# A change to a kernel

A Trainium2 kernel in Tile for eight cores. Each change is traced through the code before it is run; then its result is given, and at the end why.

## The inputs

From the reference program:

~~~python
D_MODEL = 1024
BATCH = 1
SEQ = 256
DEPTH = 2
GRID_W = 64
N_FOURIER_GROUPS = 4
FOURIER_GROUP_DIM = D_MODEL // N_FOURIER_GROUPS
N_HEADS = 16
HEAD_DIM = D_MODEL // N_HEADS
WIN_H_MAX = 8
WIN_W = 16
D_FF_DENSE = 2816
N_EXPERTS = 8
TOP_K = 2
D_FF_EXPERT = 3584
MOE_BLOCK = 256
RMS_EPS = 1e-6
N_EVEN = (DEPTH + 1) // 2
N_ODD = DEPTH // 2
kernel_name = "hybrid_fnet_natten_moe_encoder"
_drawn_inputs = setup_float32
def setup_float32(seed: int = 0) -> dict:
    key = jax.random.key(0)
    ks = jax.random.split(key, 20)
    def w(k, shape, fan_in):
        return jax.random.normal(k, shape, jnp.float32) * (fan_in ** -0.5)
    return {
        "x": jax.random.normal(ks[0], (BATCH, SEQ, D_MODEL), jnp.float32),
        "norm_mix": 1.0 + 0.02 * jax.random.normal(ks[1], (DEPTH, D_MODEL), jnp.float32),
        "norm_ffn": 1.0 + 0.02 * jax.random.normal(ks[2], (DEPTH, D_MODEL), jnp.float32),
        "fourier_w_in": w(ks[3], (N_EVEN, D_MODEL, D_MODEL), D_MODEL),
        "fourier_w_out": w(ks[4], (N_EVEN, D_MODEL, D_MODEL), D_MODEL),
        "nat_w_qkv": w(ks[5], (N_ODD, D_MODEL, 3 * D_MODEL), D_MODEL),
        "nat_rpb": 0.1 * jax.random.normal(ks[6], (N_ODD, N_HEADS, 2 * WIN_H_MAX - 1, 2 * WIN_W - 1), jnp.float32),
        "nat_w_o": w(ks[7], (N_ODD, D_MODEL, D_MODEL), D_MODEL),
        "ffn_w_gate": w(ks[8], (N_EVEN, D_MODEL, D_FF_DENSE), D_MODEL),
        "ffn_w_up": w(ks[9], (N_EVEN, D_MODEL, D_FF_DENSE), D_MODEL),
        "ffn_w_down": w(ks[10], (N_EVEN, D_FF_DENSE, D_MODEL), D_FF_DENSE),
        "router_w": w(ks[11], (N_ODD, D_MODEL, N_EXPERTS), D_MODEL),
        "router_b": 0.01 * jax.random.normal(ks[12], (N_ODD, N_EXPERTS), jnp.float32),
        "expert_w_gate": w(ks[13], (N_ODD, N_EXPERTS, D_MODEL, D_FF_EXPERT), D_MODEL),
        "expert_w_up": w(ks[14], (N_ODD, N_EXPERTS, D_MODEL, D_FF_EXPERT), D_MODEL),
        "expert_w_down": w(ks[15], (N_ODD, N_EXPERTS, D_FF_EXPERT, D_MODEL), D_FF_EXPERT),
        "final_norm": 1.0 + 0.02 * jax.random.normal(ks[16], (D_MODEL,), jnp.float32),
    }
def setup_float32(seed=0):
    import zlib
    import numpy as np
    out = dict(_drawn_inputs(seed))
    spreads = {}
    factors = {'router_b': 4.34, 'final_norm': 2.865}
    for name, (base, spread) in spreads.items():
        noise = np.random.default_rng([zlib.crc32(name.encode()), seed]).standard_normal(out[name].shape)
        drawn = base * np.exp(spread * noise) if base else spread * noise
        out[name] = __import__('jax').numpy.asarray(drawn.astype(out[name].dtype))
    for name, factor in factors.items():
        out[name] = (out[name] * factor).astype(out[name].dtype)
    return out
def setup_inputs():
    return {k: jnp.asarray(v).astype(jnp.bfloat16) for k, v in setup_float32(0).items()}
~~~

## The kernel

This version passes the check below. Parts that the changes do not touch are left out, as marked.

~~~python
import ml_dtypes
import numpy as np
from contextlib import ExitStack
import concourse.bass as bass
from concourse import mybir
BF = mybir.dt.bfloat16
F32 = mybir.dt.float32
AF = mybir.ActivationFunctionType
ALU = mybir.AluOpType
AX = mybir.AxisListType
ET = mybir.EngineType
GROUPS = [list(range(8))]
EPS = 1e-6
NEG = -1.0e30
CAP = 96
SUB = 96
REST = 256 - CAP
NFT = 28
ALL = ("core_a", "core_b", "hbm")
def input_shard_spec():
    return {
        "fourier_w_in": (None, None, ALL),
        "fourier_w_out": (None, ("core_a", "core_b"), None),
        "nat_w_o": (None, ALL, None),
        "nat_rpb": (None, ALL, None, None),
        "ffn_w_gate": (None, None, ALL),
        "ffn_w_up": (None, None, ALL),
        "ffn_w_down": (None, ALL, None),
        "expert_w_gate": (None, ALL, None, None),
        "expert_w_up": (None, ALL, None, None),
        "expert_w_down": (None, ALL, None, None),
    }
C_ID, C_SG, C_G, C_U, C_M01, C_NEG, C_IOTA, C_F, C_T, C_Q, C_N = 0, 128, 130, 258, 386, 450, 514, 610, 738, 770, 898
def _consts():
    c = np.zeros((128, C_N), np.float32)
    p = np.arange(128)
    c[:, C_ID:C_ID + 128] = np.eye(128)
    half, t, q2, l = p // 64, (p // 32) % 2, (p // 16) % 2, p % 16
    q = half * 2 + q2
    c[:, C_G:C_G + 128] = (t[:, None] == t[None]) & (l[:, None] == l[None])
    c[:, C_U:C_U + 128] = p[:, None] < p[None]
# ... lines 42 to 48 left out
    c[:, C_IOTA:C_IOTA + SUB] = np.arange(SUB)[None]
    c[:, C_F:C_F + 128] = (p[:, None] // 64 == p[None] // 64) & (p[:, None] % 64 == 63 - p[None] % 64)
    c[p, C_T + t * 16 + l] = q == 0
    c[0:4, C_Q:C_Q + 128] = np.arange(4)[:, None] == q[None]
    return c.astype(ml_dtypes.bfloat16)
def _dft():
    k = np.arange(256)
    ang = 2.0 * np.pi * ((k[:, None] * k[None]) % 256) / 256.0
    co, si = np.cos(ang) / 16.0, np.sin(ang) / 16.0
    return np.concatenate([co[:, :128], si[:, :128]], 1).astype(ml_dtypes.bfloat16)
class Kern:
    def __init__(self, tc, ins, outs):
        self.tc, self.nc, self.ins, self.outs = tc, tc.nc, ins, outs
        self.gate = None
    def dep(self, inst, on):
        self.tc.add_manual_dep(getattr(inst, "ins", inst), getattr(on, "ins", on).name,
                               mybir.DependencyInfo(mybir.DependencyClass.Sync, mybir.DependencyReason.DATA),
                               reason="queue order")
    def load(self, out, in_, eng=None):
        d = (eng or self.nc.sync).dma_start(out=out, in_=in_)
        if self.gate is not None:
            self.dep(d, self.gate)
            self.gate = None
        return d
    def stream(self, n):
        for _ in range(n):
            if not self.todo:
                return
            kind, i, j = self.todo.pop(0)
            t = self.rg.tile([128, 2048], BF, name="ring", bufs=self.RB)
            if kind == "d":
                f0, f1 = self.dsp[i][j:j + 2]
                v = t[:, :(f1 - f0) * 256].rearrange("p (k f) -> p k f", f=256)
                src = self.ins["expert_w_down"][0, 0, f0 * 128:f1 * 128, i * 256:(i + 1) * 256]
            else:
                v = t[:].rearrange("p (k f) -> p k f", k=8)
                src = self.ins["expert_w_gate" if kind == "g" else "expert_w_up"][0, 0, :, i * 256:(i + 1) * 256]
            self.load(v, src.rearrange("(k p) f -> p k f", p=128))
            self.ch[kind, i, j] = v
    def warm(self, n, ps=None):
        if ps is None:
            ps = self.pp.tile([128, 512], F32, name="ps")
        for _ in range(n):
            self.nc.tensor.matmul(ps[:], self.wsrc[:, :128], self.wsrc[:], start=True, stop=True)
    def rstd(self, ssq_ap, name):
        nc = self.nc
        n = ssq_ap.shape[-1]
        ms = self.sm.tile([128, 2], F32, name="ms" + name)
        r = self.sm.tile([128, 2], F32, name="r" + name)
        nc.vector.tensor_scalar(ms[:, :n], ssq_ap, 1.0 / 1024.0, EPS, ALU.mult, ALU.add)
        if n == 1:
            nc.vector.memset(r[:, 1:2], 1.0)
        nc.gpsimd.tensor_tensor(r[:, :n], ms[:, :n], self.mhalf[:, :n], ALU.pow)
        return r
    def a2a_start(self, cc, sem, recv, part, half=None):
        src = part[:] if half is None else part[:, half]
        if half is None:
            src = src.rearrange("s h t f -> s (h t f)")
            dst = recv[:]
            nj = 8
        else:
            src = src.rearrange("s t f -> s (t f)")
            dst = recv[half * 64:(half + 1) * 64, :, :]
            nj = 4
        return cc.remote_dma_broadcast_einops(dst, src, remote_sem=sem,
                                              rearrange="R (S p) (j f) -> S (j p) R f", sizes={"j": nj})
    def residual(self, hsrc, ident):
        ps = [self.pp.tile([128, 512], F32, name="ps") for _ in range(2)]
        for a in range(2):
            self.nc.tensor.matmul(ps[a][:, :128], ident, hsrc[:, a * 128:(a + 1) * 128], start=True, stop=False)
        return ps
    def sum_recv(self, ps, recv):
        for a in range(2):
            for r in range(8):
                self.nc.tensor.matmul(ps[a][:, :128], self.cst[:, C_ID:C_ID + 128], recv[:, r, a * 128:(a + 1) * 128], start=False, stop=r == 7)
        return [ps[a][:, :128] for a in range(2)]
    def reduce_scatter(self, part, nwarm, hsrc=None, idn=None, mid=None):
        nc, tc = self.nc, self.tc
        if hsrc is None:
            hsrc, idn = self.h[:], self.identf[:]
        recv = self.xp.tile([128, 2176], BF, name="xch", bufs=3)[:, :2048].rearrange("p (r f) -> p r f", r=8)
        with tc.collective(replica_groups=GROUPS, shared_outs=[recv], sems=1) as cc:
            (sem,) = cc.sems
            inc = self.a2a_start(cc, sem, recv, part, 0)
            inc += self.a2a_start(cc, sem, recv, part, 1)
            cc.wait_inc(sem, inc, acquire=[recv])
        ps = self.residual(hsrc, idn)
        if mid is not None:
            mid()
        self.warm(nwarm)
        return self.sum_recv(ps, recv)
    def scale_sumsq(self, y, g, out, name):
        nc = self.nc
        sq = self.wk.tile([128, 256], BF, name="sq")
        ssq = self.sm.tile([128, 2], F32, name="ssq" + name)
        for a in range(2):
            hs = slice(a * 128, (a + 1) * 128)
            nc.vector.tensor_tensor(out[:, hs], y[a], g[:, hs], ALU.mult)
            nc.scalar.activation(sq[:, hs], y[a], AF.Square, accum_out=ssq[:, a:a + 1])
        return ssq
    def tok_sum(self, ssq):
        ps = self.pp.tile([128, 512], F32, name="ps")
        for a in range(2):
            self.nc.tensor.matmul(ps[:, :1], self.gf[:], ssq[:, a:a + 1], start=a == 0, stop=a == 1)
        return ps[:, :1]
    def keep(self, y):
        for a in range(2):
            self.nc.scalar.copy(self.h[:, a * 128:(a + 1) * 128], y[a])
    def norm_gather(self, y, g, name, nw):
        nc, tc = self.nc, self.tc
        hg = self.wk.tile([128, 256], BF, name="hg")
        ssq = self.scale_sumsq(y, g, hg, name)
        mine = self.xp.tile([128, 256], BF, name="mine", bufs=2)
        for hf in range(2):
            hs = slice(hf * 128, (hf + 1) * 128)
            ps = self.pp.tile([128, 128], BF, name="ps")
            nc.tensor.transpose(ps[:], hg[:, hs], self.cst[:, C_ID:C_ID + 128])
            nc.vector.tensor_copy(mine[:, hs], ps[:])
        self.keep(y)
        r = self.rstd(self.tok_sum(ssq), name)
        self.warm(3)
        pw = self.pp.tile([128, 512], F32, name="ps")
        nc.tensor.matmul(pw[0:1, :32], r[:, 0:1], self.tsel[:], start=True, stop=True)
        rrow = self.sm.tile([1, 2, 32], BF, name="rrow" + name)
        nc.vector.tensor_copy(rrow[:, 0, :], pw[0:1, :32])
        self.gate = nc.vector.tensor_tensor(rrow[:, 1, :], pw[0:1, :32], rrow[:, 0, :], ALU.subtract)
        ev = self.xp.tile([128, 2176], BF, name="xch", bufs=3)[:, :2048].rearrange("p (r f) -> p r f", r=8)
        rall = self.xp.tile([1, 8, 2, 32], BF, name="rall" + name)
        with tc.collective(replica_groups=GROUPS, shared_outs=[ev, rall[:]], sems=2, stream="gather") as cc:
            inc = cc.remote_dma_broadcast_einops(ev, mine[:], remote_sem=cc.sems[0], repeat="R p f -> S p R f")
            inc2 = cc.remote_dma_broadcast_einops(rall[:].rearrange("o r c f -> o r (c f)"), rrow[:].rearrange("o c f -> o (c f)"), remote_sem=cc.sems[1], repeat="R p f -> S p R f")
            self.rtrig = cc.last_trigger
            cc.wait_inc(cc.sems[0], inc, acquire=[ev])
# ... lines 182 to 184 left out
        def hT(k):
            q, a = k // 2, k % 2
            return e[:, a, q // 2, q % 2]
        return hT, rall
    def rbcast(self, rall):
        nc = self.nc
        ps = self.pp.tile([128, 512], F32, name="ps")
        for c in range(2):
            nc.tensor.matmul(ps[:, :256], self.ones1[:], rall[:, :, c, :].rearrange("o r (t p) -> o t r p", t=2), start=c == 0, stop=c == 1)
        rb = self.wk.tile([128, 256], F32, name="rbc")
        nc.scalar.copy(rb[:], ps[:, :256])
        return rb
    def evac(self, i, out, in_):
        if i % 2 == 0:
            return self.nc.vector.tensor_copy(out, in_)
        return self.nc.scalar.copy(out, in_)
    def silu_mul(self, out, g, u, shape):
        nc = self.nc
        th = self.wk.tile(shape, F32, name="th", bufs=2)
        nc.scalar.activation(th[:], g, AF.Tanh, scale=0.5)
        nc.vector.scalar_tensor_tensor(th[:], th[:], 1.0, g, ALU.add, ALU.mult)
        nc.vector.scalar_tensor_tensor(out, th[:], 0.5, u, ALU.mult, ALU.mult)
    def proj_partial(self, lhs, rhs, nk):
        nc = self.nc
        part = self.wk.tile([128, 2, 2, 512], BF, name="part", bufs=2)
        for k in range(nk):
            for n in range(2):
                for t in range(2):
                    nc.tensor.matmul(self.big[2 * n + t][:], lhs(k, t), rhs(k, n), start=k == 0, stop=k == nk - 1)
                    if k == nk - 1:
                        self.gate = self.evac(t, part[:, n, t, :], self.big[2 * n + t][:])
        return part
    def overflow(self, ex, pos, sel, gate, extra):
        nc, ins, cst = self.nc, self.ins, self.cst
        wk, pp = self.wk, self.pp
# ... lines 220 to 222 left out
        posb = self.sm.tile([128, 2, 2], F32, name="posb")
        sg = wk.tile([128, 2, 2, REST], BF, name="pr")
# ... lines 225 to 229 left out
        xs = wk.tile([128, 8, REST], BF, name="w4k")
# ... lines 231 to 236 left out
        GT = wk.tile([128, 2, 256], BF, name="pT")
# ... lines 238 to 242 left out
        z = wk.tile([128, 512], BF, name="u")
# ... lines 244 to 247 left out
        w = self.xp.tile([128, 2176], BF, name="xch", bufs=3)[:, :2048].rearrange("p (j k f) -> p j k f", j=2, k=8)
        wd = wk.tile([128, 1024], BF, name="w4kb")
        a = wk.tile([128, REST], BF, name="act")
        gu = pp.tile([128, 2, REST], F32, name="ps")
# ... lines 252 to 263 left out
        ys = self.xp.tile([128, 2176], BF, name="xch", bufs=3)[:, :2048].rearrange("p (j c f) -> p j c f", j=2, c=2)
# ... lines 265 to 273 left out
    def run(self):
        with ExitStack() as st:
            tc = self.tc
            st.enter_context(tc.manual_schedule(engines={ET.PE, ET.SP}))
            self.cp = st.enter_context(tc.sbuf_pool(name="cp", bufs=1))
            self.sm = st.enter_context(tc.sbuf_pool(name="sm", bufs=1))
            self.wk = st.enter_context(tc.sbuf_pool(name="wk", bufs=1))
            self.xp = st.enter_context(tc.sbuf_pool(name="xp", bufs=1))
            self.rg = st.enter_context(tc.sbuf_pool(name="rg", bufs=1))
            self.pp = st.enter_context(tc.tile_pool(name="pp", bufs=4, space=bass.MemoryType.PSUM))
            self.pa = st.enter_context(tc.tile_pool(name="pa", bufs=1, space=bass.MemoryType.PSUM))
            self.body()
    def ring(self):
        return self.rg.tile([128, 2048], BF, name="ring", bufs=self.RB)
    def body(self):
        tc, nc, ins, outs = self.tc, self.nc, self.ins, self.outs
        cp, sm, wk, xp, rg, pp, pa = self.cp, self.sm, self.wk, self.xp, self.rg, self.pp, self.pa
        self.RB = 31
        self.ch = {}
        self.dsp = [[0, 7, 14, 21, 28]] * 3 + [[0, 7, 14, 21, 25, 28]]
        self.todo = [(k, i, 0) for i in range(14) for k in "gu"] + [("d", i, j) for i in range(4) for j in range(len(self.dsp[i]) - 1)]
        x = ins["x"]
        c_dram = nc.inline_tensor(_consts(), "c_tab")
        cs_dram = nc.inline_tensor(_dft(), "cs_tab")
        r8 = np.arange(8)
        oh_np = np.concatenate([np.eye(8), (r8 % 2 == 0)[:, None], (r8 % 2 == 1)[:, None], np.zeros((8, 6))], 1)
        oh_dram = nc.inline_tensor(oh_np.astype(np.float32), "oh_tab")
        xt = self.ring()[:].rearrange("p (t f) -> p t f", t=2)
        self.cst = cst = cp.tile([128, C_N], BF, name="cst")
        gm0 = cp.tile([128, 8], BF, name="gm0")
        sc = nc.gpsimd
        self.load(xt[:, 0, :], x[0, 0:128, :])
        self.load(cst[:, :C_G], c_dram[:, :C_G])
        self.load(xt[:, 1, :], x[0, 128:256, :])
        self.load(gm0[:], ins["norm_mix"][0, :].rearrange("(p k) -> p k", p=128))
        rt = self.ring()
        win = rt[:, :1024].rearrange("p (k c) -> p k c", k=8)
        cs = rt[:, 1024:].rearrange("p (h t c) -> p h t c", h=2, t=2)
        self.load(win, ins["fourier_w_in"][0].rearrange("(p k) c -> p k c", p=128))
        self.load(cs[:, 0], cs_dram[:, :].rearrange("(t p) f -> p t f", p=128))
        pid = nc.sync.partition_id()
        oh = cp.tile([128, 16], F32, name="oh")
        self.load(oh[:], oh_dram[bass.ds(pid, 1), :].broadcast_to([128, 16]))
        wout = self.ring()[:].rearrange("p (k f) -> p k f", k=2)
        self.load(wout, ins["fourier_w_out"][0].rearrange("(k p) f -> p k f", p=128))
        self.load(cst[:, C_G:], c_dram[:, C_G:])
        hb = cp.tile([128, 256], BF, name="hb")
        graw = cp.tile([4, 4, 256], BF, name="graw")
        rawr = cp.tile([128, 2, 219], BF, name="rawr")
        rten = ins["nat_rpb"][0].tensor
        wr = cp.tile([128, 8, 8], BF, name="wr")
        rb = cp.tile([128, 8], BF, name="rb")
        small = []
        for hq in range(2):
            for t in range(2):
                b0 = hq * 64 + t * 32
                small.append((hb[b0:b0 + 32, :], x[0, bass.ds(pid * 16 + t * 128, 16), hq * 512:(hq + 1) * 512].rearrange("p (q f) -> q p f", q=2)))
        for r2 in range(2):
            small.append((rawr[r2 * 64:(r2 + 1) * 64, :, :], bass.AP(rten, (5 - r2) * 31 - 48, [[1, 64], [465, 2], [1, 219]])))
        self.load(graw[:, 0:3:2, :], ins["norm_ffn"].rearrange("n (q f) -> q n f", q=4), sc)
        self.load(graw[:, 1, :], ins["norm_mix"][1].rearrange("(q f) -> q f", q=4), sc)
        self.load(graw[:, 3, :], ins["final_norm"].rearrange("(q f) -> q f", q=4), sc)
        self.load(wr[:], ins["router_w"][0].rearrange("(k c) e -> c k e", c=128), sc)
        self.load(rb[:], ins["router_b"][0:1, :].broadcast_to([128, 8]), sc)
        gsrc = ins["ffn_w_gate"][0].rearrange("(k p) f -> p k f", p=128)
        usrc = ins["ffn_w_up"][0].rearrange("(k p) f -> p k f", p=128)
        dsrc = ins["ffn_w_down"][0]
        t0, t1, t2, t3, t4 = [self.ring() for _ in range(5)]
        gk, uk = [None] * 8, [None] * 8
        for tl, o, src, k0, k1, dst in ((t0, 0, gsrc, 0, 5, gk), (t1, 0, gsrc, 5, 8, gk), (t1, 1056, usrc, 0, 2, uk),
                                        (t2, 0, usrc, 2, 7, uk), (t3, 0, usrc, 7, 8, uk)):
            v = tl[:, o:o + (k1 - k0) * 352].rearrange("p (k f) -> p k f", f=352)
            self.load(v, src[:, k0:k1, :])
            for k in range(k0, k1):
                dst[k] = v[:, k - k0, :]
            for _ in range(2):
                if small:
                    self.load(*small.pop(0))
        wd = [t4[:, :1024], t4[:, 1024:], t3[:96, 352:1376]]
        def load_down():
            self.load(t4[:].rearrange("p (k f) -> p k f", k=2), dsrc[0:256, :].rearrange("(k p) f -> p k f", p=128))
            self.load(wd[2], dsrc[256:352, :])
        onesb = cp.tile([128, 128], BF, name="onesb")
        nc.gpsimd.memset(onesb[:], 1.0)
        self.wsrc = cp.tile([128, 512], BF, name="wsrc")
        nc.vector.memset(self.wsrc[:], 0.0)
        self.mhalf = cp.tile([128, 32], F32, name="mhalf")
        nc.vector.memset(self.mhalf[:], -0.5)
        self.ones1 = cp.tile([1, 128], BF, name="ones1")
        nc.vector.memset(self.ones1[:], 1.0)
        ident = cst[:, C_ID:C_ID + 128]
        self.big = big = [pa.tile([128, 512], F32, name=f"big{i}") for i in range(4)]
        gm0f = cp.tile([128, 8], F32, name="gm0f")
        nc.vector.tensor_copy(gm0f[:], gm0[:])
        ssx = sm.tile([128, 2], F32, name="ssx")
        xT = wk.tile([128, 8, 256], BF, name="w4k")
        sqx = wk.tile([128, 1024], BF, name="w4kb")
# ... lines 371 to 374 left out
        for k in range(8):
            ps = pp.tile([128, 2, 128], BF, name="ps")
# ... lines 377 to 379 left out
            if k % 2 == 0:
                nc.vector.tensor_scalar(xT[:, k, :], pv, gm0f[:, k:k + 1], None, ALU.mult)
            else:
                nc.scalar.activation(xT[:, k, :], pv, AF.Copy, scale=gm0f[:, k:k + 1])
        sgf = cp.tile([128, 1], F32, name="sgf")
        nc.vector.tensor_copy(sgf[:], cst[:, C_SG:C_SG + 1])
        nc.vector.tensor_scalar(cs[:, 1], cs[:, 0], sgf[:], None, ALU.mult)
        dtab = cp.tile([128, 2, 256], BF, name="dtab")
        nc.vector.tensor_scalar(dtab[:], cs[:, :, 0, :], oh[:, 8:9], None, ALU.mult)
        nc.vector.scalar_tensor_tensor(dtab[:], cs[:, :, 1, :], oh[:, 9:10], dtab[:], ALU.mult, ALU.add)
        u = wk.tile([128, 512], BF, name="u")[:, :256].rearrange("p (t f) -> p t f", t=2)
        for t in range(2):
            ps = pp.tile([128, 512], F32, name="ps")
            for k in range(8):
                nc.tensor.matmul(ps[:, :128], xT[:, k, t * 128:(t + 1) * 128], win[:, k, :], start=k == 0, stop=k == 7)
            nc.vector.tensor_scalar(u[:, t, :], ps[:, :128], r0[:, t:t + 1], None, ALU.mult)
        self.warm(2)
        ps = pp.tile([128, 512], F32, name="ps")
# ... lines 398 to 400 left out
        pq = wk.tile([128, 2, 2, 128], BF, name="pq")
        pv = ps[:].rearrange("p (h c x) -> p c h x", h=2, c=2)
        nc.vector.tensor_copy(pq[:, 0], pv[:, 0])
        nc.scalar.activation(pq[:, 1], pv[:, 1], AF.Copy, scale=-1.0)
        self.warm(2)
        fT = wk.tile([128, 2, 256], BF, name="fT")
        for l in range(2):
            ps = pp.tile([128, 512], F32, name="ps")
# ... lines 409 to 413 left out
        part = self.proj_partial(lambda k, t: fT[:, k, t * 128:(t + 1) * 128],
                                 lambda k, n: wout[:, k, n * 512:(n + 1) * 512], 2)
        self.h = h = cp.tile([128, 256], F32, name="h")
        self.stream(2)
        self.gf = gf = cp.tile([128, 128], F32, name="gf")
        nc.gpsimd.tensor_copy(gf[:], cst[:, C_G:C_G + 128])
        self.identf = identf = cp.tile([128, 128], F32, name="identf")
        nc.gpsimd.tensor_copy(identf[:], ident)
        self.tsel = cp.tile([128, 32], F32, name="tsel")
        nc.gpsimd.tensor_copy(self.tsel[:], cst[:, C_T:C_T + 32])
        gbt = cp.tile([128, 4, 256], BF, name="gbt")
        gb = [gbt[:, i, :] for i in range(4)]
        wrf = cp.tile([128, 8, 8], F32, name="wrf")
        raw = cp.tile([128, 2, 219], BF, name="raw")
        def setup():
            gps = [pp.tile([128, 512], F32, name="ps") for _ in range(2)]
            for i in range(2):
                nc.tensor.matmul(gps[i][:], cst[0:4, C_Q:C_Q + 128], graw[:, 2 * i:2 * i + 2, :].rearrange("q a f -> q (a f)"), start=True, stop=True)
                nc.scalar.copy(gbt[:, 2 * i:2 * i + 2, :], gps[i][:].rearrange("p (a f) -> p a f", a=2))
            nc.gpsimd.tensor_copy(wrf[:], wr[:])
            psr = pp.tile([128, 512], F32, name="ps")
            nc.tensor.matmul(psr[:, :438], cst[:, C_F:C_F + 128], rawr[:].rearrange("p a b -> p (a b)"), start=True, stop=True)
            nc.scalar.copy(raw[:].rearrange("p a b -> p (a b)"), psr[:, :438])
        y = self.reduce_scatter(part, 5, hb[:], ident, setup)
        wq2, wvo = self.ring(), self.ring()
        wq = [wq2[:, :1024].rearrange("p (k f) -> p k f", k=8), wq2[:, 1024:].rearrange("p (k f) -> p k f", k=8),
              wvo[:, :1024].rearrange("p (k f) -> p k f", k=8)]
        qsrc = ins["nat_w_qkv"][0]
        def ldq(j):
            self.load(wq[j], qsrc[:, bass.ds(pid * 128 + j * 1024, 128)].rearrange("(k p) f -> p k f", p=128))
        hT, rall = self.norm_gather(y, gb[0], "1", 7)
        bias = cp.tile([128, 2, 2, 256], BF, name="bias")
        for hd in range(2):
            for t in range(2):
                bv = bias[:, hd, t, :].rearrange("p (a k) -> p a k", a=4)
                rv = bass.AP(raw[:].tensor, raw[:, hd, :].offset + (2 - 2 * t) * 31, [raw[:].ap[0], [31, 4], [1, 64]])
                bi = nc.gpsimd.tensor_tensor(bv, rv, cst[:, C_M01:C_M01 + 64].unsqueeze(1).broadcast_to([128, 4, 64]), ALU.mult)
                self.dep(bi, self.rtrig)
                nc.gpsimd.tensor_tensor(bv, bv, cst[:, C_NEG:C_NEG + 64].unsqueeze(1).broadcast_to([128, 4, 64]), ALU.add)
        load_down()
        ldq(0)
        ldq(1)
        ldq(2)
        wo = wvo[:, 1024:]
        self.load(wo, ins["nat_w_o"][0])
        self.stream(2)
        act = wk.tile([128, 3, 256], BF, name="act")
        for f in range(3):
            m = 128 if f < 2 else 96
            pg = pp.tile([128, 512], F32, name="ps")
            pu = pp.tile([128, 512], F32, name="ps")
            for j, (pst, w) in enumerate(((pg, gk), (pu, uk))):
                for k in range(8):
                    nc.tensor.matmul(pst[:m, :256], w[k][:, f * 128:f * 128 + m], hT(k), start=k == 0, stop=k == 7)
                if f == 0 and j == 0:
                    rbc = self.rbcast(rall)
            gn = wk.tile([128, 256], F32, name="gn", bufs=2)
            th = wk.tile([128, 256], F32, name="th", bufs=2)
            un = wk.tile([128, 256], F32, name="un", bufs=2)
            nc.vector.tensor_tensor(gn[:m], pg[:m, :256], rbc[:m], ALU.mult)
            nc.scalar.activation(th[:m], gn[:m], AF.Tanh, scale=0.5)
            nc.vector.tensor_tensor(un[:m], pu[:m, :256], rbc[:m], ALU.mult)
            nc.vector.scalar_tensor_tensor(gn[:m], th[:m], 1.0, gn[:m], ALU.add, ALU.mult)
            nc.vector.scalar_tensor_tensor(act[:m, f, :], gn[:m], 0.5, un[:m], ALU.mult, ALU.mult)
        part = self.proj_partial(lambda k, t: act[:128 if k < 2 else 96, k, t * 128:(t + 1) * 128],
# ... lines 479 to 484 left out
        for j in range(2):
            ps = pp.tile([128, 512], F32, name="ps")
            for k in range(8):
                nc.tensor.matmul(ps[:, :256], wq[j][:, k, :], hT(k), start=k == 0, stop=k == 7)
            o = wk.tile([128, 256], BF, name=f"qk{j}")
# ... lines 490 to 493 left out
        v = wk.tile([128, 2, 128], BF, name="v")
        psv = pp.tile([128, 512], F32, name="ps")
        def vproj(k0):
            for k in range(k0, k0 + 4):
                nc.tensor.matmul(psv[:, :256], wq[2][:, k, :], hT(k), start=k == 0, stop=k == 7)
        vT = wk.tile([128, 256], BF, name="vT")
        vproj(0)
        s = wk.tile([128, 2, 2, 256], F32, name="w4kb")
        nmax = sm.tile([128, 2, 2], F32, name="nmax")
        ssum = sm.tile([128, 2, 2], F32, name="ssum")
        pr = wk.tile([128, 2, 2, 256], BF, name="pr")
        for hd in range(2):
            ps = pp.tile([128, 2, 256], F32, name="ps")
# ... lines 507 to 518 left out
        psv = pp.tile([128, 2, 128], BF, name="ps")
# ... lines 520 to 522 left out
        aT = wk.tile([128, 256], BF, name="aT")
        pT = wk.tile([128, 2, 2, 256], BF, name="pT")
        pst = []
        for hd in range(2):
# ... lines 527 to 529 left out
            ps = pp.tile([128, 2, 256], BF, name="ps")
# ... lines 531 to 538 left out
        for hd in range(2):
            po[hd] = pp.tile([128, 512], F32, name="ps")
# ... lines 541 to 544 left out
        part = self.proj_partial(lambda k, t: aT[:, t * 128:(t + 1) * 128],
                                 lambda k, n: wo[:, n * 512:(n + 1) * 512], 1)
        self.stream(3)
        y = self.reduce_scatter(part, 12)
        hf = wk.tile([128, 256], F32, name="hf")
        ssq = self.scale_sumsq(y, gb[2], hf, "3")
        hfT = wk.tile([128, 2, 128], F32, name="hfT")
        for a in range(2):
            ps = pp.tile([128, 128], F32, name="ps")
# ... lines 554 to 556 left out
        ps = pp.tile([128, 512], F32, name="ps")
        for a in range(2):
            for q in range(4):
                w0 = (q // 2) * 64 + (q % 2) * 16
                nc.tensor.matmul(ps[:48, :8], hfT[:, a, w0:w0 + 48], wrf[:, 2 * q + a, :], start=a == 0 and q == 0, stop=a == 1 and q == 3)
        pay = xp.tile([128, 256], BF, name="pay")
        nc.scalar.activation(pay[:], hf[:], AF.Copy, scale=r[:, 0:1])
        self.keep(y)
        lg = sm.tile([64, 8], F32, name="lg")
        plg = xp.tile([64, 16], BF, name="plg")
        nc.gpsimd.memset(plg[:], 0.0)
        nc.vector.scalar_tensor_tensor(lg[:48], ps[:48, :8], r[:48, 0:1], rb[:48], ALU.mult, ALU.add)
        nc.vector.tensor_copy(plg[:48, 0:8], lg[:48])
        self.gate = nc.vector.tensor_tensor(plg[:48, 8:16], lg[:48], plg[:48, 0:8], ALU.subtract)
        evt = xp.tile([128, 2176], BF, name="xch", bufs=3)
        ev = evt[:, :2048].rearrange("p (j f) -> p j f", j=8)
        lall = xp.tile([128, 4, 16], BF, name="lall")
        with tc.collective(replica_groups=GROUPS, shared_outs=[ev, lall[:]], sems=2, stream="gather") as cc:
            inc2 = cc.remote_dma_broadcast_einops(lall[:], plg[:], remote_sem=cc.sems[1], repeat="R (j p) f -> S (R p) j f", sizes={"j": 4})
            inc = cc.remote_dma_broadcast_einops(ev, pay[:], remote_sem=cc.sems[0], repeat="R (j p) f -> S (R p) j f", sizes={"j": 8})
            cc.wait_inc(cc.sems[1], inc2, acquire=[lall[:]])
            cc.wait_inc(cc.sems[0], inc, acquire=[ev])
        self.stream(len(self.todo) - 4)
        self.warm(12)
        ex = ev.rearrange("p (h t q) f -> p t h q f", h=2, t=2)
        L = sm.tile([128, 2, 8], F32, name="L")
        nc.vector.tensor_tensor(L[:], lall[:, 0:4:2, 0:8], lall[:, 0:4:2, 8:16], ALU.add)
        m8 = sm.tile([128, 2, 8], F32, name="m8")
        lo8 = sm.tile([128, 2, 8], F32, name="lo8")
        lo = sm.tile([128, 2], F32, name="lo")
        sel = sm.tile([128, 2], F32, name="sel")
        selb = sm.tile([128, 2], BF, name="selb")
        for t in range(2):
            nc.vector.max(m8[:, t, :], L[:, t, :])
        nc.vector.tensor_tensor(lo8[:], L[:], oh[:, 0:8].unsqueeze(1).broadcast_to([128, 2, 8]), ALU.mult)
        nc.vector.tensor_reduce(lo[:], lo8[:], AX.X, ALU.add)
        nc.vector.tensor_tensor(selb[:], lo[:], m8[:, :, 1], ALU.is_ge)
        ps = pp.tile([128, 512], F32, name="ps")
        nc.tensor.matmul(ps[:, 0:1], cst[:, C_U:C_U + 128], selb[:, 0:1], start=True, stop=True)
        nc.tensor.matmul(ps[:, 1:2], cst[:, C_U:C_U + 128], selb[:, 1:2], start=True, stop=False)
        nc.tensor.matmul(ps[:, 1:2], onesb[:], selb[:, 0:1], start=False, stop=True)
        for t in range(2):
            nc.tensor.matmul(ps[:, 2:3], onesb[:], selb[:, t:t + 1], start=t == 0, stop=t == 1)
        nc.vector.tensor_tensor(sel[:], lo[:], m8[:, :, 1], ALU.is_ge)
        pos = sm.tile([128, 2], F32, name="pos")
        nc.scalar.copy(pos[:], ps[:, :2])
        posp = ps
        cnt = sm.tile([1, 1], mybir.dt.int32, name="cnt")
        nc.vector.tensor_copy(cnt[:], ps[0:1, 2:3])
        S = wk.tile([128, 2, CAP], BF, name="S")
        for t in range(2):
            nc.vector.tensor_scalar(S[:, t, :], cst[:, C_IOTA:C_IOTA + CAP], posp[:, t:t + 1], sel[:, t:t + 1], ALU.is_equal, ALU.mult)
        xs = wk.tile([128, 8, CAP], BF, name="xs")
        for kk in range(2):
            ps = pp.tile([128, 4, CAP], F32, name="ps")
# ... lines 612 to 618 left out
        d = sm.tile([128, 2, 2], F32, name="d")
        nc.vector.tensor_tensor(d[:, 0, :], lo[:], m8[:, :, 0], ALU.subtract)
        nc.vector.tensor_tensor(d[:, 1, :], m8[:, :, 1], m8[:, :, 0], ALU.subtract)
        nc.scalar.activation(d[:], d[:], AF.Exp)
        nc.vector.tensor_scalar(d[:, 1, :], d[:, 1, :], 1.0, None, ALU.add)
        nc.vector.reciprocal(d[:, 1, :], d[:, 1, :])
        gate = sm.tile([128, 2], F32, name="gate")
        nc.vector.tensor_tensor(gate[:], d[:, 0, :], d[:, 1, :], ALU.mult)
        nc.vector.tensor_tensor(gate[:], gate[:], sel[:], ALU.mult)
        GS = wk.tile([128, 2, CAP], BF, name="GS")
        for t in range(2):
            nc.vector.tensor_scalar(GS[:, t, :], cst[:, C_IOTA:C_IOTA + CAP], pos[:, t:t + 1], gate[:, t:t + 1], ALU.is_equal, ALU.mult)
        extra = wk.tile([128, 2, 2, 512], BF, name="part", bufs=2)
        nc.gpsimd.memset(extra[:], 0.0)
        ncnt = nc.values_load(cnt[0:1, 0:1], engines=[ET.PE, ET.Activation, ET.DVE, ET.Pool, ET.SP], min_val=0, max_val=256)
        aall = wk.tile([128, NFT, CAP], BF, name="aall")
        GT = wk.tile([128, 256], BF, name="GT")
        for i in range(14):
            pgu = pp.tile([128, 2, 2, CAP], F32, name="ps")
# ... lines 638 to 642 left out
            if i == 1:
                ps = pp.tile([128, 2, 128], BF, name="ps")
# ... lines 645 to 651 left out
        part = wk.tile([128, 2, 2, 512], BF, name="part", bufs=2)
        yT = wk.tile([128, 4, 2, CAP], BF, name="yT")
        ys = wk.tile([128, 4, 256], BF, name="ys")
        recv = xp.tile([128, 2176], BF, name="xch", bufs=3)[:, :2048].rearrange("p (r f) -> p r f", r=8)
        def down(cb):
            pss = [pp.tile([128, 512], F32, name="ps") for _ in range(2)]
            for j in range(4):
                for c in range(2):
                    for f in range(7):
                        nc.tensor.matmul(pss[c][:, :CAP], self.ch["d", cb, j][:, f, c * 128:(c + 1) * 128], aall[:, j * 7 + f, :],
                                         start=j == 0 and f == 0, stop=j == 3 and f == 6)
            if cb == 0:
                for c in range(3):
                    prime(c)
            for c in range(2):
                self.evac(c, yT[:, cb, c, :], pss[c][:, :CAP])
        def down_rows(cb, after):
            ps = pp.tile([128, 512], F32, name="ps")
            d = self.dsp[cb]
            for j in range(len(d) - 1):
                for f in range(d[j], d[j + 1]):
                    nc.tensor.matmul(ps[:CAP, :256], aall[:, f, :], self.ch["d", cb, j][:, f - d[j], :], start=f == 0, stop=f == NFT - 1)
                if after:
                    after.pop(0)()
            for c in range(2):
                self.evac(c, ys[:CAP, cb, c * 128:(c + 1) * 128], ps[:CAP, c * 128:(c + 1) * 128])
        def flip(cb):
            ps = pp.tile([128, 2, 128], BF, name="ps")
            for c in range(2):
                nc.tensor.transpose(ps[:CAP, c, :], yT[:, cb, c, :], ident)
            self.evac(cb, ys[:CAP, cb, :], ps[:CAP].rearrange("p a b -> p (a b)"))
        def prime(cb):
            nc.tensor.matmul(big[cb][:].rearrange("p (t f) -> p t f", t=2), ident,
                             extra[:, cb // 2, :, (cb % 2) * 256:(cb % 2) * 256 + 256], start=True, stop=False)
        def comb(cb):
            for t in range(2):
                nc.tensor.matmul(big[cb][:, t * 256:(t + 1) * 256], GT[:CAP, t * 128:(t + 1) * 128], ys[:CAP, cb, :], start=False, stop=t == 1)
            for t in range(2):
                self.evac(t, part[:, cb // 2, t, (cb % 2) * 256:(cb % 2) * 256 + 256], big[cb][:, t * 256:(t + 1) * 256])
        sems = [None, None]
        with tc.collective(replica_groups=GROUPS, shared_outs=[recv], sems=2) as cc:
# ... lines 693 to 699 left out
            comb(1)
            incs.append(self.a2a_start(cc, cc.sems[0], recv, part, 0))
            down_rows(3, [lambda: flip(2), lambda: comb(2), lambda: prime(3)])
            self.warm(3, big[0])
            comb(3)
            self.warm(2, big[0])
            incs.append(self.a2a_start(cc, cc.sems[1], recv, part, 1))
            for hq in range(2):
                cc.wait_inc(cc.sems[hq], incs[hq], acquire=[recv[hq * 64:(hq + 1) * 64]])
        ps = self.residual(h[:], identf[:])
        self.warm(5)
        y = self.sum_recv(ps, recv)
        on = xp.tile([128, 256], BF, name="on")
        ssq = self.scale_sumsq(y, gb[3], on, "4")
        r = self.rstd(self.tok_sum(ssq), "4")
        ov = xp.tile([128, 2176], BF, name="xch", bufs=3)[:, :2048].rearrange("p (r f) -> p r f", r=8)
        rt = xp.tile([128, 8, 2], F32, name="rt")
        with tc.collective(replica_groups=GROUPS, shared_outs=[ov, rt[:]], sems=3, stream="gather") as cc:
            incs = [cc.remote_dma_broadcast_einops(ov[:, 4 * hq:4 * hq + 4, :], on[hq * 64:(hq + 1) * 64, :], remote_sem=cc.sems[hq],
                                                   repeat="R (j p) f -> S (R p) j f", sizes={"j": 4}) for hq in range(2)]
            inc2 = cc.remote_dma_broadcast_einops(rt[:], r[:], remote_sem=cc.sems[2], repeat="R (j p) f -> S (R p) j f", sizes={"j": 8})
            cc.wait_inc(cc.sems[0], incs[0], acquire=[ov[:, 0:4, :]])
            cc.wait_inc(cc.sems[2], inc2, acquire=[rt[:]])
            cc.wait_inc(cc.sems[1], incs[1], acquire=[ov[:, 4:8, :]])
        oview = ov.rearrange("p (h t q) f -> p h t (q f)", h=2, t=2)
        os_ = wk.tile([128, 2, 2, 512], BF, name="w4kb")
        for hq in range(2):
            for t in range(2):
                nc.vector.tensor_scalar(os_[:, hq, t, :], oview[:, hq, t], rt[:, 2 * t, 0:1], None, ALU.mult)
            (nc.sync if hq == 0 else nc.scalar).dma_start(
                out=outs[0][0, :, hq * 512:(hq + 1) * 512].rearrange("(t p) f -> p t f", p=128), in_=os_[:, hq])
def kernel(tc, ins, outs):
    Kern(tc, ins, outs).run()
~~~

## The check

Each version is built for the chip and then run in the instruction-level simulator with its race detector on. The run must end, and the outputs must be finite and agree with the reference within bounds. A version can fail by a data race, a semaphore race, a deadlock, NaN or inf, wrong values, a read of memory that it has not written, or a refusal by the build. The simulator fills memory that was never written with NaN and refuses most reads of bytes that still belong to an earlier tile. Tile gives a tile its slot at its first write; tiles of one tag take their slots in the order in which the code first writes them, while other ready work may be reordered; a deadlock over slots is found when the kernel is built.

## Change 1, to the kernel above

~~~diff
--- before.py
+++ after.py
@@ -60,6 +60,7 @@
     def __init__(self, tc, ins, outs):
         self.tc, self.nc, self.ins, self.outs = tc, tc.nc, ins, outs
         self.gate = None
+        self.half = None
     def dep(self, inst, on):
         self.tc.add_manual_dep(getattr(inst, "ins", inst), getattr(on, "ins", on).name,
                                mybir.DependencyInfo(mybir.DependencyClass.Sync, mybir.DependencyReason.DATA),
@@ -71,20 +72,26 @@
             self.gate = None
         return d
     def stream(self, n):
-        for _ in range(n):
-            if not self.todo:
-                return
-            kind, i, j = self.todo.pop(0)
-            t = self.rg.tile([128, 2048], BF, name="ring", bufs=self.RB)
+        while n > 0 and self.todo:
+            kind, i, j = self.todo[0]
             if kind == "d":
                 f0, f1 = self.dsp[i][j:j + 2]
-                v = t[:, :(f1 - f0) * 256].rearrange("p (k f) -> p k f", f=256)
-                src = self.ins["expert_w_down"][0, 0, f0 * 128:f1 * 128, i * 256:(i + 1) * 256]
+                src = self.ins["expert_w_down"][0, 0, f0 * 128:f1 * 128, i * 256:(i + 1) * 256].rearrange("(k p) f -> p k f", p=128)
+                nk = f1 - f0
             else:
-                v = t[:].rearrange("p (k f) -> p k f", k=8)
-                src = self.ins["expert_w_gate" if kind == "g" else "expert_w_up"][0, 0, :, i * 256:(i + 1) * 256]
-            self.load(v, src.rearrange("(k p) f -> p k f", p=128))
-            self.ch[kind, i, j] = v
+                src = self.ins["expert_w_gate" if kind == "g" else "expert_w_up"][0, 0, :, i * 256:(i + 1) * 256].rearrange("(k p) f -> p k f", p=128)
+                nk = 8
+            if self.half is None:
+                self.ch[kind, i, j] = self.ring()[:, :nk * 256].rearrange("p (k f) -> p k f", f=256)
+                k0 = 0
+            else:
+                k0 = self.half
+            k1 = k0 + nk // 2 if n == 0.5 and k0 == 0 else nk
+            self.load(self.ch[kind, i, j][:, k0:k1], src[:, k0:k1])
+            self.half = None if k1 == nk else k1
+            n -= (k1 - k0) / nk
+            if k1 == nk:
+                self.todo.pop(0)
     def warm(self, n, ps=None):
         if ps is None:
             ps = self.pp.tile([128, 512], F32, name="ps")
@@ -98,7 +105,7 @@
         nc.vector.tensor_scalar(ms[:, :n], ssq_ap, 1.0 / 1024.0, EPS, ALU.mult, ALU.add)
         if n == 1:
             nc.vector.memset(r[:, 1:2], 1.0)
-        nc.gpsimd.tensor_tensor(r[:, :n], ms[:, :n], self.mhalf[:, :n], ALU.pow)
+        self.powi = nc.gpsimd.tensor_tensor(r[:, :n], ms[:, :n], self.mhalf[:, :n], ALU.pow)
         return r
     def a2a_start(self, cc, sem, recv, part, half=None):
         src = part[:] if half is None else part[:, half]
@@ -171,7 +178,8 @@
         nc.tensor.matmul(pw[0:1, :32], r[:, 0:1], self.tsel[:], start=True, stop=True)
         rrow = self.sm.tile([1, 2, 32], BF, name="rrow" + name)
         nc.vector.tensor_copy(rrow[:, 0, :], pw[0:1, :32])
-        self.gate = nc.vector.tensor_tensor(rrow[:, 1, :], pw[0:1, :32], rrow[:, 0, :], ALU.subtract)
+        self.gate = self.powi
+        nc.vector.tensor_tensor(rrow[:, 1, :], pw[0:1, :32], rrow[:, 0, :], ALU.subtract)
         ev = self.xp.tile([128, 2176], BF, name="xch", bufs=3)[:, :2048].rearrange("p (r f) -> p r f", r=8)
         rall = self.xp.tile([1, 8, 2, 32], BF, name="rall" + name)
         with tc.collective(replica_groups=GROUPS, shared_outs=[ev, rall[:]], sems=2, stream="gather") as cc:
@@ -311,17 +319,18 @@
         cs = rt[:, 1024:].rearrange("p (h t c) -> p h t c", h=2, t=2)
         self.load(win, ins["fourier_w_in"][0].rearrange("(p k) c -> p k c", p=128))
         self.load(cs[:, 0], cs_dram[:, :].rearrange("(t p) f -> p t f", p=128))
+        wout = self.ring()[:].rearrange("p (k f) -> p k f", k=2)
+        self.load(wout, ins["fourier_w_out"][0].rearrange("(k p) f -> p k f", p=128))
         pid = nc.sync.partition_id()
         oh = cp.tile([128, 16], F32, name="oh")
         self.load(oh[:], oh_dram[bass.ds(pid, 1), :].broadcast_to([128, 16]))
-        wout = self.ring()[:].rearrange("p (k f) -> p k f", k=2)
-        self.load(wout, ins["fourier_w_out"][0].rearrange("(k p) f -> p k f", p=128))
         self.load(cst[:, C_G:], c_dram[:, C_G:])
         hb = cp.tile([128, 256], BF, name="hb")
-        graw = cp.tile([4, 4, 256], BF, name="graw")
-        rawr = cp.tile([128, 2, 219], BF, name="rawr")
+        rt3 = self.ring()
+        graw = rt3[:4, :1024].rearrange("p (a f) -> p a f", a=4)
+        rawr = cp.tile([128, 2, 256], BF, name="rawr")
         rten = ins["nat_rpb"][0].tensor
-        wr = cp.tile([128, 8, 8], BF, name="wr")
+        wr = rt3[:8, 1024:]
         rb = cp.tile([128, 8], BF, name="rb")
         small = []
         for hq in range(2):
@@ -329,11 +338,11 @@
                 b0 = hq * 64 + t * 32
                 small.append((hb[b0:b0 + 32, :], x[0, bass.ds(pid * 16 + t * 128, 16), hq * 512:(hq + 1) * 512].rearrange("p (q f) -> q p f", q=2)))
         for r2 in range(2):
-            small.append((rawr[r2 * 64:(r2 + 1) * 64, :, :], bass.AP(rten, (5 - r2) * 31 - 48, [[1, 64], [465, 2], [1, 219]])))
+            small.append((rawr[r2 * 64:(r2 + 1) * 64, :, :], bass.AP(rten, (5 - r2) * 31 - 48, [[1, 64], [465, 2], [1, 256]])))
         self.load(graw[:, 0:3:2, :], ins["norm_ffn"].rearrange("n (q f) -> q n f", q=4), sc)
         self.load(graw[:, 1, :], ins["norm_mix"][1].rearrange("(q f) -> q f", q=4), sc)
         self.load(graw[:, 3, :], ins["final_norm"].rearrange("(q f) -> q f", q=4), sc)
-        self.load(wr[:], ins["router_w"][0].rearrange("(k c) e -> c k e", c=128), sc)
+        self.load(wr, ins["router_w"][0].rearrange("(k c) e -> k (c e)", c=128), sc)
         self.load(rb[:], ins["router_b"][0:1, :].broadcast_to([128, 8]), sc)
         gsrc = ins["ffn_w_gate"][0].rearrange("(k p) f -> p k f", p=128)
         usrc = ins["ffn_w_up"][0].rearrange("(k p) f -> p k f", p=128)
@@ -349,6 +358,7 @@
             for _ in range(2):
                 if small:
                     self.load(*small.pop(0))
+        self.stream(0.5)
         wd = [t4[:, :1024], t4[:, 1024:], t3[:96, 352:1376]]
         def load_down():
             self.load(t4[:].rearrange("p (k f) -> p k f", k=2), dsrc[0:256, :].rearrange("(k p) f -> p k f", p=128))
@@ -430,9 +440,12 @@
             for i in range(2):
                 nc.tensor.matmul(gps[i][:], cst[0:4, C_Q:C_Q + 128], graw[:, 2 * i:2 * i + 2, :].rearrange("q a f -> q (a f)"), start=True, stop=True)
                 nc.scalar.copy(gbt[:, 2 * i:2 * i + 2, :], gps[i][:].rearrange("p (a f) -> p a f", a=2))
-            nc.gpsimd.tensor_copy(wrf[:], wr[:])
+            psw = pp.tile([128, 8, 8], BF, name="ps")
+            for e in range(8):
+                nc.tensor.transpose(psw[:, e, :], wr.rearrange("k (c e) -> k e c", e=8)[:, e, :], cst[:8, C_ID:C_ID + 8])
+            nc.scalar.copy(wrf[:], psw[:].rearrange("p e k -> p k e"))
             psr = pp.tile([128, 512], F32, name="ps")
-            nc.tensor.matmul(psr[:, :438], cst[:, C_F:C_F + 128], rawr[:].rearrange("p a b -> p (a b)"), start=True, stop=True)
+            nc.tensor.matmul(psr[:, :438].rearrange("p (a b) -> p a b", a=2), cst[:, C_F:C_F + 128], rawr[:, :, :219], start=True, stop=True)
             nc.scalar.copy(raw[:].rearrange("p a b -> p (a b)"), psr[:, :438])
         y = self.reduce_scatter(part, 5, hb[:], ident, setup)
         wq2, wvo = self.ring(), self.ring()
@@ -576,7 +589,7 @@
             inc = cc.remote_dma_broadcast_einops(ev, pay[:], remote_sem=cc.sems[0], repeat="R (j p) f -> S (R p) j f", sizes={"j": 8})
             cc.wait_inc(cc.sems[1], inc2, acquire=[lall[:]])
             cc.wait_inc(cc.sems[0], inc, acquire=[ev])
-        self.stream(len(self.todo) - 4)
+        self.stream(len(self.todo) - 4 - (0.5 if self.half else 0))
         self.warm(12)
         ex = ev.rearrange("p (h t q) f -> p t h q f", h=2, t=2)
         L = sm.tile([128, 2, 8], F32, name="L")
@@ -725,8 +738,10 @@
         os_ = wk.tile([128, 2, 2, 512], BF, name="w4kb")
         for hq in range(2):
             for t in range(2):
-                nc.vector.tensor_scalar(os_[:, hq, t, :], oview[:, hq, t], rt[:, 2 * t, 0:1], None, ALU.mult)
-            (nc.sync if hq == 0 else nc.scalar).dma_start(
-                out=outs[0][0, :, hq * 512:(hq + 1) * 512].rearrange("(t p) f -> p t f", p=128), in_=os_[:, hq])
+                if t == 0:
+                    nc.vector.tensor_scalar(os_[:, hq, t, :], oview[:, hq, t], rt[:, 2 * t, 0:1], None, ALU.mult)
+                else:
+                    nc.scalar.activation(os_[:, hq, t, :], oview[:, hq, t], AF.Copy, scale=rt[:, 2 * t, 0:1])
+                (nc.sync if t == 0 else nc.scalar).dma_start(out=outs[0][0, t * 128:(t + 1) * 128, hq * 512:(hq + 1) * 512], in_=os_[:, hq, t])
 def kernel(tc, ins, outs):
     Kern(tc, ins, outs).run()
~~~

### Trace

1. The diff in order.
 - `__init__`: adds `self.half = None`.
 - `stream`: may load half a chunk; touches ring tiles, `self.ch`, `self.todo`.
 - `rstd`: keeps the pow instruction in `self.powi`.
 - `norm_gather`: the gate is now the pow, not the subtract.
 - Loads: `wout` goes before `oh`; `graw` and `wr` move into a ring tile `rt3`; `rawr` rows grow from 219 to 256.
 - Router load: rows `k (c e)` on 8 partitions.
 - `self.stream(0.5)` after the gate/up loads.
 - `setup`: eight PE transposes into a bf16 `ps` tile, a copy to `wrf`, and a sliced `rawr` operand.
 - Late `stream`: count corrected by 0.5.
 - Output: t=1 scaled on ScalarE, four DMAs.

2. Does the fractional stream skip or repeat rows? `todo` has 28 + 4+4+4+5 = 45 items. `stream(0.5)`: item g0, `half` None, `k0=0`, `k1 = 0 + 8//2 = 4`; rows 0:4 load, `half=4`, n=0, g0 stays in `todo`. `stream(2)`: `k0=4`, `k1=8`, n=1.5, pop; u0 whole, n=0.5; g1 rows 0:4, `half=4`, n=0. Every later integer call before the late call starts with a half and ends with a half. Quotients are 0.5 and 1.0, exact, so `n == 0.5` compares safely.

3. The late call: with `half=4` and `len(todo)=L`, n = L-4.5. The pending half takes 0.5 and one pop, leaving n = L-5 whole items and 4 items in `todo`, with `half` None. That equals the old remainder, so later integer calls (left out) see whole items. Could a "d" chunk of 7 be split as 3/7 and leave a ragged float? It would need `n == 0.5` at `k0==0`; the pending half belongs to an early g/u chunk, and after it n is an integer. No "d" chunk is split.

4. The chunk views: `self.ring()[:, :nk*256]` arranged with f=256 gives [128, nk, 256], as before for both kinds. The second half is written through the same stored view `self.ch[kind, i, j][:, k0:k1]`, so the expert matmuls read 8 written rows under the old name.

5. Does one more ring tile deadlock SP? First-write order: xt, rt, wout, rt3, t0 to t3, g0, u0, g1, then t4, wq2, wvo and the other chunks. `t4` is first written in `load_down`, long before 31 tiles exist. Total is 11 + 45 = 56 tiles on 31 slots. By the end of the late stream 52 are written, so 21 slots must be reused: 11 early tiles plus 10 chunks (i=0 to 4). Formerly 51 written, 20 reused: 10 early plus 10 chunks. `rt3` is last read in `setup`, far earlier, so the extra tile supplies its own slot. Taken in rotation, tile 51 waits for tile 20, which is chunk 9 (u4), already issued on SP. PE needs nothing later on SP to finish u4. The wait runs forward.

6. `rt3` bytes: `graw` is partitions 0:4, columns 0:1024; `wr` is partitions 0:8, columns 1024:2048. Three gpsimd loads fill all four `graw` rows and one fills `wr`. The regions are disjoint and nothing unwritten is read.

7. `wr` values: row k holds element (c, e) at c*8+e, from router row k*128+c. `wr.rearrange("k (c e) -> k e c", e=8)[:, e, :]` is [8, 128] with step 8. Transposed against `cst[:8, C_ID:C_ID+8]`, an 8x8 identity, it gives [128, 8] with out[c, k] = W[k*128+c, e]. The copy with `p e k -> p k e` writes `wrf[c, k, e]`, which is what `wrf[:, 2*q+a, :]` expects; bf16 moves are exact.

8. Is the bf16 transpose output legal? The Trainium skill states that a 2-byte transpose writes pairs as 4-byte words, correct when runs are unit step, even and 4-byte aligned. Each run is 8 elements starting at e*16 bytes, so each lands in place. The skill also says it clears the bank's bits; `psw` has its own bank, and the open `residual` groups sit in other banks. ScalarE may read bf16 PSUM and writes SBUF.

9. PSUM slots in `setup`: `residual` holds 2 of 4 `ps` slots, `gps` takes 2. `psw` waits for the copy out of `gps[0]`, `psr` for that of `gps[1]`, `warm` for `psw`'s copy. Each copy depends only on matmuls ahead of the waiter in PE order, so no cycle forms.

10. `rawr` bounds: the local table has 2*15*31 = 930 elements. For r2=0 the offset is 155-48 = 107 and the highest index is 107+63+465+255 = 890. For r2=1 the range is 76 to 859. Both fit. Both halves of 64 partitions are written; the loop drains all 6 `small` entries in its first 3 trips. The matmul reads `[:, :, :219]` into a 2x219 view of the same 438 columns. In SBUF `rawr` gains 148 bytes and `cp` loses `graw` and `wr`, 2048 + 128.

11. Gate: does losing the subtract as gate uncover data? `self.gate` only orders the next queue load, after the first `norm_gather` `load_down`, which writes `t4` and `t3`. It reads nothing from `rrow`; the transfer of `rrow` still depends on the subtract through its own bytes. The pow precedes the load in program order, and `self.powi` is set by the `rstd` call a few lines above. `norm_gather` has three unseen lines after its wait; nothing rests on them.

12. `wout` before `oh`: neither reads the other, and `pid` is still defined before `oh` and `small` use it.

13. Output: `oview[:, hq, t]` is [128, 512]; `AF.Copy` with a [128,1] fp32 `scale` multiplies each token by `rt[:, 2*t, 0:1]`, as VectorE did. `rt` and both halves of `ov` are acquired by waits before these reads, and tile dependencies carry that to ScalarE. The four DMAs cover token rows t*128 to t*128+128 and 512 columns by hq: disjoint and complete. Each reads only its own quarter of `os_`; VectorE and ScalarE write separate quarters.

14. No place led to a failure. The riskiest new access is the half-loaded ring chunk carried across calls; it is closed by `k0 = self.half` with the pop only at `k1 == nk`, plus the 0.5 correction in the late call. The router transpose comes next, closed by the `p e k -> p k e` copy. The forecast is that the version passes.

Verdict before the run: it passes the check (chance of passing: 88 in 100).

### Result

The version passed the check.

## Why change 1 passed

A near version deadlocked:

~~~text
concourse.bass_interp.DeadlockException: Deadlock detected!
Tile ring_889 (needed by I-890, InstDMACopy from kernel.py::69) is waiting for a slot of tag 'ring' (without tag= or offset=, a tile's tag is its name) of pool 'rg' (bufs=31); all of that tag's slots are held by ring_632, ring_634, ring_636, ring_638, ring_746, ring_748, ring_750, ring_841, ring_843, ring_845, ring_847, ring_849, ring_851, ring_853, ring_855, ring_857, ring_859, ring_861, ring_863, ring_865, ring_867, ring_869, ring_871, ring_873, ring_875, ring_877, ring_879, ring_881, ring_883, ring_885, ring_887.
[cut]
~~~

From that version to this one:

~~~diff
--- before.py
+++ after.py
@@ -590,5 +590,5 @@
             cc.wait_inc(cc.sems[1], inc2, acquire=[lall[:]])
             cc.wait_inc(cc.sems[0], inc, acquire=[ev])
-        self.stream(len(self.todo) - 4)
+        self.stream(len(self.todo) - 4 - (0.5 if self.half else 0))
         self.warm(12)
         ex = ev.rearrange("p (h t q) f -> p t h q f", h=2, t=2)
~~~

The place closest to breaking is the ring, at the late call on SP. `stream(0.5)` leaves a half chunk pending, and each integer call passes that half on. The late call subtracts 0.5, so it finishes the pending half, loads whole chunks and stops with 41 of the 45 chunks started and `self.half` None.

The near version used `self.stream(len(self.todo) - 4)`. There the last 0.5 met `if n == 0.5 and k0 == 0`, so a 42nd chunk, `("d", 3, 1)`, was started with 3 of its 7 row blocks and needed one more ring slot. That is the only difference, so `ring_889` is that tile.

The message lists 31 holders. By count they are chunks 11 to 41, so the oldest, `ring_632`, is chunk 11, the gate chunk of `i` = 5. The earlier tiles, with the chunks of `i` = 0 to 4, had given up their slots. SP, kept in program order by `manual_schedule`, stood at this load.

Why the reads of chunk 11 could not go ahead is not shown. Likely the left-out lines of the `i` loop hold work that needs SP past this load. In the passing version the last late tile reuses chunk 10's slot and goes through. The rule comes from the code and the message: this call may start no chunk beyond the 41st.

On a chip. No chip run of this version is shown, and a pass in the simulator leaves that open.

The trace in hindsight. Step 3 decided it: it ran the corrected late call to 4 chunks left and `half` None. It did not show what the missing 0.5 would cost.

Step 5 numbers tiles and chunks from 0, where this section counts from 1. Its tile 51, tile 20 and "chunk 9 (u4)" are the 52nd tile, the 21st tile and chunk 10 here, so its last wait is the right one.

Step 5's "PE needs nothing later on SP to finish u4" rested on left-out lines of the `i` loop. The result bears it out for the build, with no room for another chunk.

The pass also settles, in the simulator, the doubts over the router transpose, `rawr` and the gate.

To carry over. When a load stream on an in-order queue is cut into fractions, run the count through its last trip and check that no extra ring tile is started ahead of the work that must free its slot.
